# A change to a kernel

A Trainium2 kernel in raw Bass. Each change is traced through the code before it is run; then its result is given, and at the end why.

## The inputs

From the reference program:

~~~python
D_MODEL = 1024
BATCH = 1
SEQ = 1024
DEPTH = 1
DEC_BATCH = 8
DEC_SEQ = 4
PAST_LEN = 8192
PAGE_SIZE = 128
HEAD_DIM = 64
N_HEADS = 8
D_ATTN = N_HEADS * HEAD_DIM
D_CONV = D_MODEL - D_ATTN
CONV_WIDTH = 3
WINDOWS = (128, 512, 2048)
DILATIONS = (1, 4, 16)
MAX_WINDOW = max(WINDOWS)
Q_BLOCK = 128
D_IN = 3 * D_ATTN + 3 * D_CONV
D_FF = -(-8 * D_MODEL // (3 * 256)) * 256
RMS_EPS = 1e-6
ATTN_SCALE = HEAD_DIM ** -0.5
NEG_INF = -1e30
kernel_name = "hymba_longnet_shortconv_step"
_drawn_inputs = setup_inputs
def setup_inputs(seed: int = 0) -> dict:
    key = jax.random.key(seed)
    ks = jax.random.split(key, 16)
    f32 = jnp.float32
    n_buf = min(MAX_WINDOW, PAST_LEN)
    def nrm(k, shape, scale):
        return jax.random.normal(k, shape, f32) * scale
    return {
        'x_prompt': nrm(ks[0], (BATCH, SEQ, D_MODEL), 1.0),
        'x_sample': nrm(ks[1], (DEC_BATCH, DEC_SEQ, D_MODEL), 1.0),
        'state_attn_k': nrm(ks[2], (DEPTH, DEC_BATCH, n_buf, N_HEADS, HEAD_DIM), 1.0),
        'state_attn_v': nrm(ks[3], (DEPTH, DEC_BATCH, n_buf, N_HEADS, HEAD_DIM), 1.0),
        'state_conv': nrm(ks[4], (DEPTH, DEC_BATCH, CONV_WIDTH - 1, D_CONV), 1.0),
        'norm_mix_g': 1.0 + nrm(ks[5], (DEPTH, D_MODEL), 0.01),
        'w_in': nrm(ks[6], (DEPTH, D_MODEL, D_IN), D_MODEL ** -0.5),
        'w_conv': nrm(ks[7], (DEPTH, CONV_WIDTH, D_CONV), CONV_WIDTH ** -0.5),
        'w_out': nrm(ks[8], (DEPTH, D_ATTN + D_CONV, D_MODEL), (D_ATTN + D_CONV) ** -0.5),
        'norm_ffn_g': 1.0 + nrm(ks[9], (DEPTH, D_MODEL), 0.01),
        'w_gate': nrm(ks[10], (DEPTH, D_MODEL, D_FF), D_MODEL ** -0.5),
        'w_up': nrm(ks[11], (DEPTH, D_MODEL, D_FF), D_MODEL ** -0.5),
        'w_down': nrm(ks[12], (DEPTH, D_FF, D_MODEL), D_FF ** -0.5),
        'norm_final_g': 1.0 + nrm(ks[13], (D_MODEL,), 0.01),
    }
def setup_inputs(seed=0):
    import zlib
    import numpy as np
    out = dict(_drawn_inputs(seed))
    spreads = {}
    factors = {'norm_mix_g': 3.827,
     'norm_ffn_g': 39.864,
     'norm_final_g': 30.028,
     'state_attn_k': 2.942,
     'state_attn_v': 3.572}
    for name, (base, spread) in spreads.items():
        noise = np.random.default_rng([zlib.crc32(name.encode()), seed]).standard_normal(out[name].shape)
        drawn = base * np.exp(spread * noise) if base else spread * noise
        out[name] = __import__('jax').numpy.asarray(drawn.astype(out[name].dtype))
    for name, factor in factors.items():
        out[name] = (out[name] * factor).astype(out[name].dtype)
    return out
~~~

## The kernel

This version passes the check below. Parts that the changes do not touch are left out, as marked.

~~~python
from contextlib import ExitStack
import numpy as np
import concourse.bass as bass
from concourse import mybir
F32 = mybir.dt.float32
F32R = mybir.dt.float32r
I32 = mybir.dt.int32
I16 = mybir.dt.int16
ALU = mybir.AluOpType
ACT = mybir.ActivationFunctionType
AX = mybir.AxisListType
P = 128
D = 1024
KT = D // P
# ... lines 15 to 17 left out
TOK = PROMPT + SAMP
# ... lines 19 to 30 left out
QC = TOK // 4
# ... lines 32 to 52 left out
def build(nc, xT, w, gains, taps, conv_state, state_k, state_v, yT, kT, v_out, conv_tail):
    with ExitStack() as ctx:
        def sb(name, shape, dt=F32):
            return ctx.enter_context(nc.sbuf_tensor(name, shape, dt))
        def sem(name):
            return ctx.enter_context(nc.semaphore(name))
        resid = sb("resid", [P, KT * TOK])
        res = resid[:, :].rearrange("p (k t) -> p k t", k=KT)
        ident = sb("ident", [P, P])
        ones = sb("ones", [P, P])
        g_sb = sb("g_sb", [P, 3, KT])
        r_last = sb("r_last", [P, 4, 3])
# ... lines 65 to 147 left out
        sq_part = [region["e"][:, QC * i:QC * i + QC] for i in range(4)]
        ssum_h = [place(("e", 2)), place(("c", 7))]
        wide = [place(at)[:, P * i:P * i + P] for at in (("c", 6), ("b", 15)) for i in range(3)]
# ... lines 151 to 188 left out
        ps = ctx.enter_context(nc.psum_tensor("ps", [P, 8, 512], F32))
# ... lines 190 to 202 left out
        y_out = sem("y_out")
# ... lines 204 to 213 left out
        ss_done = sem("ss_done")
        half_cols, half_spread = sem("half_cols"), sem("half_spread")
        job_done, gate_done = sem("job_done"), sem("gate_done")
        step_done, tile_done = sem("step_done"), sem("tile_done")
        s_scored, s_turned, s_pv, s_chan = sem("s_scored"), sem("s_turned"), sem("s_pv"), sem("s_chan")
        scored, turned, pv_done = sem("scored"), sem("turned"), sem("pv_done")
        sq_done, root, hi_done = sem("sq_done"), sem("root"), sem("hi_done")
        row_copied, val_copied, h_copied, conv_hi = sem("row_copied"), sem("val_copied"), sem("h_copied"), sem("conv_hi")
        s_exped, s_copied = sem("s_exped"), sem("s_copied")
        exped, act_copied, mix_hi, v_kept = sem("exped"), sem("act_copied"), sem("mix_hi"), sem("v_kept")
        h_sq = sem("h_sq")
        half_hi, half_root = sem("half_hi"), sem("half_root")
        p1_kept, u2_kept, p7_kept, silu1, silu2 = (sem(n) for n in ("p1_kept", "u2_kept", "p7_kept", "silu1", "silu2"))
        down_high, last_sq = sem("down_high"), sem("last_sq")
        dve_chain = sem("dve_chain")
        half_mean, half_rec, half_broad = sem("half_mean"), sem("half_rec"), sem("half_broad")
        mean_sq, y_done, last_done = sem("mean_sq"), sem("y_done"), sem("last_done")
        kept, own_put = sem("kept"), sem("own_put")
        c_used, b_used, tail_done = sem("c_used"), sem("b_used"), sem("tail_done")
        s_biased, s_weighed, s_kept, s_mixed = sem("s_biased"), sem("s_weighed"), sem("s_kept"), sem("s_mixed")
        biased, rec_done = sem("biased"), sem("rec_done")
        dve_copied, mixed, mix_lo = sem("dve_copied"), sem("mixed"), sem("mix_lo")
        h_done, h_ss = sem("h_done"), sem("h_ss")
        last_summed, last_mean, last_root, last_rec, last_broad, last_spread = (
            sem(n) for n in ("last_summed", "last_mean", "last_root", "last_rec", "last_broad", "last_spread"))
        t_made, gate1, gate2, up2, hidden1, hidden2, dve_lo = (
# ... lines 240 to 245 stand in the diff
        def half(h):
            return slice(HT * h, HT * (h + 1))
        def quarter(c):
            return slice(QC * c, QC * (c + 1))
        def two_banks(b):
            return ps[:, b:b + 2, 0:QC]
        def slots(pos, n=1):
            return slice(512 * (pos % SLOTS), 512 * (pos % SLOTS) + 512 * n)
        w_hi_row, w_lo_row = (t[:, :, :].rearrange("p r n -> p (r n)") for t in (w_hi, w_lo))
        def raw(what, f):
            return raws[LOAD[what, f] % RAWS]
        def raw_ready(eng, what, f):
            eng.wait_ge(raw_in[LOAD[what, f] % RAWS], 16 * (LOAD[what, f] // RAWS + 1))
        def split_ready(eng, key):
            if key in DVE_LOWS:
                eng.wait_ge(dve_split, DVE_LOWS.index(key) + 1)
            else:
                eng.wait_ge(half_split, LO_NO[key])
        def half_unit(f, product):
            if f == 0:
                return raw("gate" if product == "G" else "up", f)
            g, u = raw("gate", f), raw("up", f)
            return {"P1": g[:, 0:512], "P2": g[:, 512:1024], "P6": t2, "P7": u[:, 0:512], "P5": t1,
                    "P4": g[:, 512:1024], "P3": u[:, 512:1024]}[product]
        def half_slots(f, product):
            return slots(POS[f, product], 1 if f else 2)
# ... lines 272 to 306 left out
        def out_half(product, m):
            n, h = {"P1": (m, 0), "P2": (m, 0), "P6": (m, 1), "P4": (m, 1), "P5": (m + 4, 1), "P7": (m + 4, 1),
                    "P3": (m + 4, 0)}[product]
            return res[:, n, half(h)].rearrange("p (x t) -> p x t", x=2)
# ... lines 311 to 317 left out
        def _(sp):
# ... lines 319 to 323 left out
            sp.dma_start(g_sb[:, :, :], gains).then_inc(x_in[0], 16)
            sp.dma_start(res[:, 0, :], xT[:, 0, :]).then_inc(x_in[0], 16)
            sp.dma_start(w_stage[:, 0, 0:256], w[0][:, 0:256]).then_inc(part_in, 16)
            sp.dma_start(res[:, 1, :], xT[:, 1, :]).then_inc(x_in[1], 16)
            sp.dma_start(w_stage[:, 0, 256:1024], w[0][:, 256:1024]).then_inc(w_in[0], 16)
            for k in range(2, KT):
                sp.dma_start(res[:, k, :], xT[:, k, :]).then_inc(x_in[k], 16)
# ... lines 331 to 418 left out
            sp.dma_start(conv_tail, tail_sb[:, :, :]).then_inc(y_out, 16)
            for k in range(KT):
                sp.dma_start(res[:, k, :], xT[:, k, :]).then_inc(x_in[k], 16)
            for u in range(OUT0 + 3 + STAGE, FFN0):
                unit(u)
            sp.wait_ge(y_out, 16)
# ... lines 425 to 500 left out
            load_down(3)
            split_ready(sp, (FT - 1, "P4"))
            load_down(4)
            load_down(5)
            split_ready(sp, (FT - 1, "P3"))
            load_down(6)
            load_down(7)
            load_hidden("a22", 0)
            sp.wait_ge(gate_done, GATE_NO[FT - 1, "P2"])
            load_hidden("a11", 1)
            sp.wait_ge(gate_done, GATE_NO[FT - 1, "P6"])
            load_hidden("a21", 0)
            load_hidden("a22", 1)
            load_hidden("a21", 1)
            sp.wait_ge(gate_done, GATE_NO[FT - 1, "P5"])
            load_hidden("a11", 2)
            load_hidden("a21", 2)
            for s in range(DOWN_RAWS, DOWN_RAWS + 4):
                load_down(s)
            store_hidden(0, FT - 1)
            store_hidden(1, FT - 1)
            sp.wait_ge(h_out[1][1], 16 * HK)
            load_hidden("a22", 2)
            for s in range(DOWN_RAWS + 4, DOWN_RAWS + 10):
                load_down(s)
            sp.wait_ge(h_out[0][1], 16 * HK)
            for piece in range(3):
# ... lines 528 to 538 stand in the diff
            chain(pool.memset(ident[:, :], 0.0))
            pool.memset(ones[:, :], 1.0).then_inc(made, 1)
            chain(pool.affine_select(out=ident[:, :], in_=ident[:, :], compare_op=ALU.not_equal, fill=1.0,
                                     base=0, pattern=[[-1, P]], channel_multiplier=1))
            def split(u, slot, stage, arrived, released, hi=None, lo=None):
                pool.wait_ge(w_in[stage], arrived)
                if released is not None:
                    pool.wait_ge(job_done, released)
                    pool.tensor_tensor(gate_cell[:, 0:1], ones[:, 0:1], ones[:, 0:1], ALU.mult)
                hi, lo = (w_hi[:, slot, :], w_lo[:, slot, :]) if hi is None else (hi, lo)
                pool.tensor_copy(hi, w_stage[:, stage, :]).then_inc(w_split, 1)
                pool.wait_ge(w_split, 2 * u + 1)
                pool.tensor_tensor(lo, w_stage[:, stage, :], f32(hi), ALU.subtract).then_inc(w_split, 1)
            def straight(u):
                if QK_UNITS < u < CONV0:
                    split(u, None, u % STAGE, 16 * (u // STAGE + 1), None, v_hi[u - QK_UNITS], v_lo[u - QK_UNITS])
                    return
                before = u - 2 * RING if CONV0 <= u < CONV0 + 2 else u - RING
                if u == CONV0 + 2:
                    before = QK_UNITS
                if u in (OUT0 + 3, OUT0 + 4):
                    split(u, None, u % STAGE, 16 * (u // STAGE + 1), None, *late_units[u - OUT0 - 3])
                    return
                if u >= OUT0 + 5:
                    split(u, u - OUT0 - 5, u % STAGE, 16 * (u // STAGE + 1), jobs_through(u - 5))
                    return
                split(u, u % RING, u % STAGE, 16 * (u // STAGE + 1), jobs_through(before) if u >= RING else None)
# ... lines 566 to 592 left out
            def spread_reciprocals(t):
# ... lines 594 to 599 left out
                pool.tensor_copy(recip[t % 4].rearrange("p (h d) -> p h d", h=2),
                                 row_rec[:, x:x + 2].unsqueeze(2).broadcast_to([P, 2, HD])).then_inc(spread, 1)
# ... lines 602 to 625 left out
            def down_lows(s):
                for x, (source, (hi, lo)) in enumerate(((down_words(s), down_weights(s)), (down_source(s), down_moving(s)))):
# ... lines 628 to 646 left out
            def second_hidden(f):
                pool.wait_ge(silu2, f + 1)
                pool.wait_ge(up2, f)
                pool.tensor_tensor(b2, b2, b3, ALU.mult).then_inc(hidden2, 1)
# ... lines 651 to 656 left out
            weight_low(1, "P1")
            weight_low(1, "P2")
            last_weight_sum(1)
            weight_low(1, "P7")
            weight_low(2, "P1")
            weight_low(1, "P4")
            weight_low(1, "P6")
            weight_low(1, "P3")
            second_hidden(1)
            last_weight_sum(2)
            weight_low(2, "P5")
            weight_low(2, "P4")
            weight_low(2, "P3")
            for f in range(2, FT):
                if f > 2:
                    weight_low(f, "P3")
                if f == FT - 1:
                    for step in range(POOL_STEPS - 1):
                        down_lows(step)
                    second_hidden(f)
                    down_lows(POOL_STEPS - 1)
                else:
                    weight_low(f + 1, "P1")
                    weight_sums(f + 1)
                    weight_low(f + 1, "P2")
                    last_weight_sum(f + 1)
                    for product in ("P6", "P7", "P5"):
# ... lines 684 to 689 stand in the diff
                pe.wait_ge(w_split, 2 * u + 2)
            def three_pass(out, unit_slot, k, wcols, rhs_hi, rhs_lo, first, last):
                hi, lo = w_hi[:, unit_slot, wcols], w_lo[:, unit_slot, wcols]
                pe.matmul(out, hi, rhs_hi, start=first, stop=False)
                pe.matmul(out, hi, rhs_lo, start=False, stop=False)
                return pe.matmul(out, lo, rhs_hi, start=False, stop=last)
            def tile_job(bank, c, slot):
                for k in range(KT):
                    mm = three_pass(ps[:, bank, 0:CH], slot, k, slice(P * k, P * k + P),
                                    act_hi[:, k, cols(c)], act_lo[:, k, cols(c)], k == 0, k == KT - 1)
                mm.then_inc(job_done, 1)
            pe.wait_ge(made, 1)
            pe.wait_ge(part_split, 2)
            for k in range(KT):
                if k == 2:
                    unit_ready(0)
                pe.wait_ge(raw_lo, k + 1)
                for c in range(NC):
                    mm = three_pass(ps[:, IN_BANK + c, 0:CH], 0, k, slice(P * k, P * k + P),
                                    act_hi[:, k, cols(c)], act_lo[:, k, cols(c)], k == 0, k == KT - 1)
                    if k == KT - 1:
                        mm.then_inc(job_done, 1)
            def first_sum(c):
                if c < 2:
                    pe.wait_ge(sq_added, KT - 1)
                else:
                    pe.wait_ge(mean_sq, 1)
                pe.matmul(ps[:, c % 2, 0:CH], ones[:, :], ssum[:, cols(c)], start=True, stop=True).then_inc(ss_done, 1)
            def column_sums():
                pe.wait_ge(mean_sq, 2)
                for tt in range(VT):
                    m = P if tt < VT - 1 else SAMP
                    mm = pe.matmul(ps[0:m, 1, tt:tt + 1], ssum[:, P * tt:P * tt + m], ones[:, 0:1], start=True, stop=True)
# ... lines 723 to 747 left out
            def sample_turn(b):
                first, own = SAMP * (1 - b), KEYS * b
                pe.wait_ge(s_exped, b + 1)
                for i in range(KBLK):
                    mm = pe.transpose(ps[:, i // 4, P * (i % 4):P * (i % 4) + P],
                                      s_row[:, first + P * i:first + P * i + P], ident[:, :])
                pe.transpose(ps[0:SAMP, 1, 384:512], s_row[:, own:own + SAMP], ident[:, :]).then_inc(s_turned, 1)
# ... lines 755 to 794 left out
            def scores(t):
# ... lines 796 to 804 left out
                for x, half in enumerate(sorted(score_halves(t))):
# ... lines 806 to 811 left out
            def turn(t, second=(False, True), heads=(0, 1, 2)):
                for f in range(fills_through(t - 1), fills_through(t)):
# ... lines 814 to 819 left out
                    if h == 2:
                        u = t // 2 - 1
                        pe.wait_ge(spread, 2 * u + 2)
                        for x in range(2):
                            mm = pe.transpose(ps[:, 4 + f % 3, P * x:P * x + P], recip[(2 * u + x) % 4], ident[:, :])
# ... lines 825 to 827 left out
                    for k in range(nk):
                        mm = pe.transpose(ps[:, 4 + f % 3, P * k:P * k + P],
                                          prow(t, h)[:, P * (k0 + k):P * (k0 + k) + P], ident[:, :])
# ... lines 831 to 851 left out
            def out_job(j):
# ... lines 853 to 863 left out
                out = ps[:, j % OUT_BANKS, 0:QC]
                for i, k in enumerate((4, 5, 6, 7, 0, 1, 2, 3)):
# ... lines 866 to 868 left out
                    wk, tk = slice(P * k, P * k + P), quarter(c)
# ... lines 870 to 948 left out
            def last_columns(q):
# ... lines 950 to 952 left out
                for i, o in enumerate(HALF_TILES):
                    at = QC * (q % 2) + o
                    mm = pe.matmul(ps[:, COLUMN_BANK[q], i:i + 1], ssum_h[q // 2][:, at:at + P], ones[:, 0:1],
                                   start=True, stop=True)
                mm.then_inc(last_summed, 1)
            def keep_busy(times):
                pe.wait_ge(last_mean, 2)
                for _ in range(times):
                    pe.matmul(ps[:, 0, 0:P], ones[:, :], ones[:, :], start=True, stop=True)
            def final_columns():
                pe.wait_ge(last_ss, 21)
                for i, o in enumerate(HALF_TILES):
                    pe.matmul(ps[:, 1 + 2 * i, 0:1], ssum_h[1][:, QC + o:QC + o + P], ones[:, 0:1], start=True, stop=False)
                keep_busy(2)
                pe.wait_ge(last_sq, 24)
                for i, o in enumerate(HALF_TILES):
                    mm = pe.matmul(ps[:, 1 + 2 * i, 0:1], sq_part[3][:, o:o + P], ones[:, 0:1], start=False, stop=True)
                mm.then_inc(last_summed, 1)
                keep_busy(7)
            def last_rows(q):
                pe.wait_ge(last_broad, 3 * q + 3)
                if q == 1:
                    pe.wait_ge(down_put, TILES[6] + 3)
                for i, o in enumerate(HALF_TILES):
                    mm = pe.transpose(ps[:, ROW_BANK[q], o:o + P], wide[3 * (q % 2) + i], ident[:, :])
                mm.then_inc(last_spread, 1)
            def half_columns(h):
                pe.wait_ge(h_ss, HALF_END[h])
                for x in range(2):
                    for i, o in enumerate(HALF_TILES):
                        at = HT * h + QC * x + o
                        mm = pe.matmul(ps[:, 4, 3 * x + i:3 * x + i + 1], ssum_o[:, at:at + P], ones[:, 0:1],
                                       start=True, stop=True)
                mm.then_inc(half_cols, 1)
            def half_rows(h):
                pe.wait_ge(half_broad, 6 * h + 6)
                for x in range(2):
                    for i, o in enumerate(HALF_TILES):
                        mm = pe.transpose(ps[:, RSTD_BANK[h] + x, o:o + P], wide_h[:, 3 * x + i, :], ident[:, :])
# ... lines 992 to 998 left out
            def plain_job(product):
# ... lines 1000 to 1012 left out
                for x in range(2):
                    out, tk = ps[:, bank + x, 0:QC], slice(QC * x, QC * x + QC)
# ... lines 1015 to 1027 left out
            def gate_job(f, product):
# ... lines 1029 to 1060 left out
                for x in range(2):
                    out, tk = ps[:, bank + x, 0:QC], slice(QC * x, QC * x + QC)
# ... lines 1063 to 1070 left out
            def bank_free(i, m):
# ... lines 1072 to 1081 left out
                if DOWN_PRODUCTS[i] == "P7" and m == 0:
                    pe.wait_ge(last_done, KT)
            def down_tile(s, m, x):
# ... lines 1085 to 1087 left out
                out, wk, tk = ps[:, 2 * m + x, 0:QC], slice(P * m, P * m + P), slice(QC * x, QC * x + QC)
# ... lines 1089 to 1122 left out
                down_product(i)
            first_pass(4)
            for k in range(HK):
                for m in range(4):
                    mm = down_tile(4 * HK + k, m, 1)
                    if k == HK - 1:
                        mm.then_inc(tile_done, 1)
                if k < HK - 1:
                    mm.then_inc(step_done, 1)
                if k == 3:
                    last_columns(0)
                if k == 6:
                    last_rows(0)
            down_product(5)
            first_pass(6)
            for m in range(4):
                for k in range(HK):
                    mm = down_tile(6 * HK + k, m, 1)
                    if (m, k) == (0, 3):
                        last_columns(1)
                    if (m, k) == (0, 8):
                        last_columns(2)
                    if (m, k) == (1, 6):
                        last_rows(2)
                mm.then_inc(tile_done, 1)
                if m == 0:
                    last_rows(1)
            final_columns()
            last_rows(3)
        @block.scalar
        def _(act):
            def copy(out, in_):
                return act.activation(out, in_, ACT.Copy)
            def take_root(c):
                act.wait_ge(mean_sq, c + 1)
                act.activation(r_in[:, cols(c)], r_in[:, cols(c)], ACT.Sqrt).then_inc(root, 1)
            def combo_high(which, y, k, made):
                act.wait_ge(y_done, made)
                copy(which[0][:, k, :], y[:, k, :]).then_inc(hi_done, 1)
            def raw_high(k):
                act.wait_ge(x_in[k], 16 if k else 32)
                act.activation(act_hi[:, k, :], res[:, k, :], ACT.Copy, scale=g_sb[:, 0, k:k + 1]).then_inc(raw_hi, 1)
            def raw_square(k):
                if k >= 3:
                    act.wait_ge(sq_added, k - 2)
                act.activation(sq[k % 2] if k else ssum, res[:, k, :], ACT.Square).then_inc(sq_done, 1)
            for k in range(KT):
                raw_high(k)
            raw_square(0)
            act.wait_ge(w_in[1], 16)
            act.wait_ge(w_split, 2)
            copy(w_hi[:, 1, :], w_stage[:, 1, :]).then_inc(w_split, 1)
            for k in range(1, KT):
                raw_square(k)
            for c in range(NC):
                take_root(c)
            act.wait_ge(col_mean, 1)
            act.activation(r_col[:, :], r_col[:, :], ACT.Sqrt).then_inc(col_root, 1)
            act.wait_ge(col_rec, 1)
# ... lines 1182 to 1198 left out
            def sample_turned(b):
# ... lines 1200 to 1202 left out
                copy(s_turn[:, 0:4, :], ps[:, 0, :].rearrange("p (i r) -> p i r", i=4)).then_inc(s_copied, 1)
                copy(s_turn[:, 4:7, :], ps[:, 1, 0:384].rearrange("p (i r) -> p i r", i=3)).then_inc(s_copied, 1)
                copy(s_turn[0:SAMP, 7, :], ps[0:SAMP, 1, 384:512]).then_inc(s_copied, 1)
            def conv_high(p):
                act.wait_ge(b_used, NC * p + NC)
                copy(pair_hi[:, p, :], acc_c).then_inc(conv_hi, 1)
# ... lines 1209 to 1220 left out
            def turned_copies(t, sums):
                for f in range(fills_through(t - 1), fills_through(t)):
                    if copies(f)[0] == 0 and (FILLS[f][1] == 2) == sums:
# ... lines 1224 to 1229 left out
                        copy(*fill_tiles(f)).then_inc(act_copied, 1)
            def mixed_high(u):
                g, q = u // 4, 256 * (u % 4)
                act.wait_ge(mixed, u + 1)
                copy(act_hi[:, g, q:q + 256], o_mixed[u % 2]).then_inc(mix_hi, 1)
# ... lines 1235 to 1250 left out
            def square(j):
# ... lines 1252 to 1258 left out
                act.activation(ps[:, 5, 0:QC], res[:, n, quarter(c)], ACT.Square).then_inc(h_sq, 1)
            def bank_of(f):
                return 6 if f % 2 else 2
            def keep_p1(f):
# ... lines 1263 to 1265 left out
                copy(b1[f % 2], two_banks(bank_of(f))).then_inc(p1_kept, 1)
            def keep_u2(f):
                act.wait_ge(gate_done, GATE_NO[f, "P6"])
                act.wait_ge(h_out[1][(f - 1) % 2], 16 * ((f - 1) // 2 + 1))
                copy(b2, two_banks(bank_of(f))).then_inc(u2_kept, 1)
            def keep_p7(f):
# ... lines 1272 to 1274 left out
                copy(b3, two_banks(0)).then_inc(p7_kept, 1)
# ... lines 1276 to 1290 left out
            def weight_high(f, product):
# ... lines 1292 to 1298 left out
                copy(w_hi_row[:, half_slots(f, product)], half_unit(f, product)).then_inc(half_hi, 1)
            def down_highs(s):
# ... lines 1301 to 1315 left out
                copy(down_weights(s)[0], down_words(s)).then_inc(down_high, 1)
# ... lines 1317 to 1320 left out
                copy(down_moving(s)[0], down_source(s)).then_inc(down_high, 1)
# ... lines 1322 to 1324 left out
            def half_wide(h):
# ... lines 1326 to 1328 left out
                for i in range(3):
                    act.activation(wide_h[:, i, :], ones[:, :], ACT.Copy, scale=r_half[:, h, i:i + 1]).then_inc(half_broad, 1)
# ... lines 1331 to 1410 left out
            down_highs(0)
            down_highs(1)
            keep_p7(FT - 1)
            down_highs(2)
            down_highs(3)
            silu_second(FT - 1)
            down_highs(4)
            down_highs(5)
            def late_square(h, m):
                act.wait_ge(down_put, (TILES[4] - 4, TILES[6] - 4)[h] + m + 1)
                if h == 0 and m == 0:
                    for i in range(2):
                        act.wait_ge(h_out[0][i], 16 * HK)
                        act.wait_ge(h_out[1][i], 16 * HK)
                if m == 3:
                    act.wait_ge(last_ss, 11 * h + 1)
                elif h:
                    act.wait_ge(last_ss, 11)
                act.activation(sq_half[m % 2] if m else ssum_h[h], res[:, 4 + m, half(h)], ACT.Square).then_inc(last_sq, 1)
            def part_square(q, m):
                act.wait_ge(down_put, PART_PUT[q] + m + 1)
                act.wait_ge(last_ss, 11 * (q // 2) + 3 + (m + 1 if q % 2 else 0))
                act.activation(sq_part[m], res[:, m, quarter(q)], ACT.Square).then_inc(last_sq, 1)
            def last_roots(q):
                act.wait_ge(last_mean, q + 1)
                act.activation(r_last[:, q, :], r_last[:, q, :], ACT.Sqrt).then_inc(last_root, 1)
            def last_wide(q):
# ... lines 1438 to 1444 stand in the diff
                down_highs(step)
                for h, m in LATE_BEHIND.get(step, []):
                    late_square(h, m)
                if step == 48:
                    act.activation(r_last[:, 3, 0:1], ones[:, 0:1], ACT.Sqrt)
                if step == 49:
                    for m in range(4):
                        part_square(0, m)
                for m in PARTS_BEHIND.get(step, []):
                    part_square(1, m)
                if step == 57:
                    last_roots(0)
                if step == 58:
                    last_wide(0)
            for m in range(4):
                part_square(2, m)
            last_roots(1)
            last_wide(1)
            part_square(3, 0)
            last_roots(2)
            last_wide(2)
            for m in range(1, 4):
# ... lines 1467 to 1472 stand in the diff
            def count_steps(out, age, age_n, n_i, a, b, scale):
                yield chain(dve.tensor_scalar(n_i, age_n, 3, None, ALU.bitwise_and))
                yield chain(dve.tensor_scalar(b, n_i, 0.0, None, ALU.is_equal))
                yield chain(dve.scalar_tensor_tensor(a, age, 512.0, b, ALU.is_le, ALU.mult))
                yield chain(dve.scalar_tensor_tensor(a, age, 128.0, a, ALU.is_le, ALU.add))
                yield chain(dve.tensor_scalar(n_i, age_n, 15, None, ALU.bitwise_and))
                yield chain(dve.tensor_scalar(b, n_i, 0.0, None, ALU.is_equal))
                yield chain(dve.scalar_tensor_tensor(b, age, 2048.0, b, ALU.is_le, ALU.mult))
                yield chain(dve.tensor_tensor(a, a, b, ALU.add))
                yield chain(dve.scalar_tensor_tensor(a, age, 0.0, a, ALU.is_ge, ALU.mult))
                yield chain(dve.tensor_scalar(b, a, 0.0, MASKED * scale, ALU.is_equal, ALU.mult))
                yield chain(dve.tensor_scalar(out, a, 2.0, LN2 * scale, ALU.is_equal, ALU.mult))
                yield chain(dve.tensor_tensor(out, out, b, ALU.add))
                yield chain(dve.tensor_scalar(b, a, 3.0, LN3 * scale, ALU.is_equal, ALU.mult))
                yield chain(dve.tensor_tensor(out, out, b, ALU.add))
            def row_constants():
                chain(dve.tensor_scalar(row_i[:, 1:2], row_i[:, 0:1], 3, None, ALU.arith_shift_right))
                chain(dve.tensor_scalar(row_i[:, 2:3], row_i[:, 1:2], 3, None, ALU.bitwise_and))
                chain(dve.tensor_scalar(row_i[:, 3:4], row_i[:, 0:1], 7, None, ALU.bitwise_and))
                chain(dve.tensor_copy(row_f[:, 1:4], row_i[:, 1:4]))
                chain(dve.tensor_scalar(slope_i[:, :], row_f[:, 3:4], -2.0 ** 23, 129 * 2.0 ** 23, ALU.mult, ALU.add))
                chain(dve.tensor_scalar(slope_n[:, :], slope_i[:, :].bitcast(F32), -1.0, None, ALU.mult))
                chain(dve.tensor_scalar(head_mask[:, :, :], head_i, row_f[:, 3:4], None, ALU.is_equal))
                chain(dve.tensor_scalar(sel_t[:, :], col_i[:, :], row_f[:, 1:2], None, ALU.is_equal))
            def key_steps():
                token, turn = row_f[:, 1:2], row_f[:, 2:3]
                own = key_age.rearrange("p (n k) -> p n k", k=SAMP)[:, 0:30:29, :]
# ... lines 1500 to 1503 left out
                yield chain(dve.scalar_tensor_tensor(own, own, 1.0, ok, ALU.add, ALU.mult))
# ... lines 1505 to 1507 left out
                yield chain(dve.scalar_tensor_tensor(key_bias, key_age, slope_n[:, 0:1], key_bias, ALU.mult, ALU.add))
# ... lines 1509 to 1512 left out
            def mean_square(c):
                dve.wait_ge(ss_done, c + 1)
                dve.tensor_scalar(r_in[:, cols(c)], ps[:, c % 2, 0:CH], 1.0 / D, EPS, ALU.mult, ALU.add).then_inc(mean_sq, 1)
            def half_means(h):
                dve.wait_ge(half_cols, h + 1)
                dve.tensor_scalar(r_half[:, h, :], ps[:, 4, 0:6], 1.0 / D, EPS, ALU.mult, ALU.add).then_inc(half_mean, 1)
            def half_reciprocals(h):
# ... lines 1520 to 1524 left out
                for i in range(3, 6):
                    dve.tensor_scalar(wide_h[:, i, :], ones[:, :], r_half[:, h, i:i + 1], None, ALU.mult).then_inc(half_broad, 1)
            def normal(out, k, kk, h):
                dve.wait_ge(half_spread, h + 1)
                dve.scalar_tensor_tensor(out[:, k, :].rearrange("p (x t) -> p x t", x=2),
                                         res[:, kk, half(h)].rearrange("p (x t) -> p x t", x=2), g_sb[:, 1, kk:kk + 1],
                                         two_banks(RSTD_BANK[h]), ALU.mult, ALU.mult).then_inc(y_done, 1)
# ... lines 1532 to 1537 left out
            def raw_low(k):
                dve.wait_ge(raw_hi, k + 1)
                dve.scalar_tensor_tensor(act_lo[:, k, :], res[:, k, :], g_sb[:, 0, k:k + 1], f32(act_hi[:, k, :]),
                                         ALU.mult, ALU.subtract).then_inc(raw_lo, 1)
# ... lines 1542 to 1549 left out
            def column_rstd():
                dve.wait_ge(col_root, 1)
                dve.reciprocal(r_col[:, :], r_col[:, :]).then_inc(col_rec, 1)
                chain(dve.tensor_tensor(r_in2, r_in, r_in, ALU.mult))
# ... lines 1554 to 1563 left out
            def put_own(m):
# ... lines 1565 to 1567 left out
                dve.tensor_copy(k_ring[m % 2][:, :, KEYS * b:KEYS * b + SAMP],
                                k_s[:, hp, :].unsqueeze(1).broadcast_to([P, 4, SAMP])).then_inc(own_put, 1)
            def row_out(j):
# ... lines 1571 to 1573 left out
                dve.tensor_tensor(out32[:, j % OUT_RING, :], ps[:, IN_BANK + j % 6, 0:CH], r_in[:, cols(QK_ORDER[j][1])],
                                  ALU.mult).then_inc(row_copied, 1)
# ... lines 1576 to 1578 left out
            dve.tensor_scalar(r_col[:, 0:VT - 1], ps[:, 1, 0:VT - 1], 1.0 / D, EPS, ALU.mult, ALU.add)
            dve.tensor_scalar(r_col[0:SAMP, VT - 1:VT], ps[0:SAMP, 1, VT - 1:VT], 1.0 / D, EPS, ALU.mult, ALU.add
# ... lines 1581 to 1631 left out
            def sample_weighed(b):
# ... lines 1633 to 1635 left out
                dve.scalar_tensor_tensor(o_b, ps[:, 2, :], s_rec[:, b:b + 1],
                                         head_mask[:, :, :].rearrange("p h d -> p (h d)"), ALU.mult,
                                         ALU.mult).then_inc(s_weighed, 1)
# ... lines 1639 to 1642 left out
            def conv_gated(p):
                for c in range(NC):
                    cj = 9 * p + c
                    dve.wait_ge(job_done, QK_JOBS + V_JOBS + cj + 1)
                    dve.tensor_tensor(h_c[:, cols(c)], ps[:, conv_bank(cj), 0:CH], r_in2[:, cols(c)],
                                      ALU.mult).then_inc(h_copied, 1)
                for c in range(NC):
# ... lines 1650 to 1653 left out
                    if c < NC - 1:
                        dve.tensor_tensor(u_c[:, 2 + CH * c:2 + CH * c + CH], gate, h_c[:, cols(c)],
                                          ALU.mult).then_inc(c_used, 1)
                    else:
                        n = CH - SAMP
                        chain(dve.tensor_tensor(u_c[:, 2 + CH * c:2 + PROMPT], gate[:, 0:n], h_c[:, CH * c:PROMPT], ALU.mult))
                        dve.tensor_tensor(u_s[:, :, 2:6], gate[:, n:CH].rearrange("p (b t) -> p b t", b=NB),
                                          h_c[:, PROMPT:].rearrange("p (b t) -> p b t", b=NB),
                                          ALU.mult).then_inc(c_used, 1)
                chain(dve.tensor_copy(u_s[:, :, 0:2], cst_sb[:, p, :, :]))
                dve.wait_ge(c_used, NC * p + NC)
            def conv_taps(p):
# ... lines 1666 to 1668 left out
                for k in range(3):
                    w_k = taps_sb[:, p, k:k + 1]
                    for acc, u in ((acc_c[:, 0:PROMPT], u_c[:, k:k + PROMPT]), (acc_s, u_s[:, :, k:k + NT])):
                        if k == 0:
                            chain(dve.tensor_scalar(acc, u, w_k, None, ALU.mult))
                        else:
                            chain(dve.scalar_tensor_tensor(acc, u, w_k, acc, ALU.mult, ALU.add))
                chain(dve.tensor_tensor(acc_c, acc_c, r_in, ALU.mult))
# ... lines 1677 to 1679 left out
            def conv_out(p, c):
                cj = 9 * p + 2 * NC + c
                dve.wait_ge(job_done, QK_JOBS + V_JOBS + cj + 1)
                dve.tensor_tensor(acc_c[:, cols(c)], ps[:, conv_bank(cj), 0:CH], acc_c[:, cols(c)],
                                  ALU.mult).then_inc(b_used, 1)
            def head_bias(g, h):
                chain(dve.scalar_tensor_tensor(bias_h[h][g % 2], age_i[:, :], -8.0 * SLOPE[2 * g + h], count8,
                                               ALU.mult, ALU.add))
# ... lines 1688 to 1706 left out
            def mixed_out(u):
                dve.wait_ge(pv_done, u + 1)
                dve.wait_ge(act_copied, copies(rec_fill(u))[1])
                dve.tensor_tensor(o_mixed[u % 2], ps[:, 7, 0:256], o_mixed[u % 2], ALU.mult).then_inc(mixed, 1)
# ... lines 1711 to 1775 left out
            def add_product(j):
# ... lines 1777 to 1779 left out
                dve.tensor_tensor(res[:, n, quarter(c)], ps[:, j % OUT_BANKS, 0:QC], res[:, n, quarter(c)],
                                  ALU.add).then_inc(h_done, 1)
            def add_squares(j):
                n, c = OUT_ORDER[j]
                dve.wait_ge(h_sq, j + 1)
                if n == 0:
                    dve.tensor_copy(ssum_o[:, quarter(c)], ps[:, 5, 0:QC]).then_inc(h_ss, 1)
                else:
                    dve.wait_ge(h_ss, OUT_ORDER.index((n - 1, c)) + 1)
                    dve.tensor_tensor(ssum_o[:, quarter(c)], ps[:, 5, 0:QC], ssum_o[:, quarter(c)], ALU.add
# ... lines 1790 to 1802 left out
            def first_hidden(f):
                dve.wait_ge(gate_done, GATE_NO[f, "P3" if f else "U1"])
                dve.wait_ge(silu1, f + 1)
                dve.tensor_tensor(b1[f % 2], two_banks(6 if f % 2 else 2), b1[f % 2], ALU.mult).then_inc(hidden1, 1)
            def plain_hidden():
                dve.wait_ge(gate_done, GATE_NO[0, "U2"])
                dve.wait_ge(silu2, 1)
                dve.tensor_tensor(b2, two_banks(2), b2, ALU.mult).then_inc(hidden2, 1)
# ... lines 1811 to 1857 left out
            def down_lows(s):
                for x, (source, (hi, lo)) in enumerate(((down_words(s), down_weights(s)), (down_source(s), down_moving(s)))):
                    dve.wait_ge(down_high, 2 * AT[s] + x + 1)
                    dve.tensor_tensor(lo, source, f32(hi), ALU.subtract).then_inc(down_low, 1)
            def put_down(i, m):
                dve.wait_ge(tile_done, TILES[i] + m + 1)
                out = out_half(DOWN_PRODUCTS[i], m)
                dve.tensor_tensor(out, two_banks(2 * m), out, ALU.add).then_inc(down_put, 1)
            def put_part(q, m):
                dve.wait_ge(tile_done, PART_PUT[q] + m + 1)
                out = res[:, m, quarter(q)]
                dve.tensor_tensor(out, ps[:, 2 * m + q % 2, 0:QC], out, ALU.add).then_inc(down_put, 1)
            def add_late_square(h, m):
                dve.wait_ge(last_sq, 12 * h + m + 1)
                if m > 1:
                    dve.wait_ge(last_ss, 11 * h + m - 1)
                dve.tensor_tensor(ssum_h[h], ssum_h[h], sq_half[m % 2], ALU.add).then_inc(last_ss, 1)
            def add_part_square(q, m):
                h = q // 2
                dve.wait_ge(last_sq, 12 * h + 4 + 4 * (q % 2) + m + 1)
                dve.wait_ge(last_ss, 11 * h + 3 + 4 * (q % 2) + m)
                at = ssum_h[h][:, QC * (q % 2):QC * (q % 2) + QC]
                dve.tensor_tensor(at, at, sq_part[m], ALU.add).then_inc(last_ss, 1)
            def last_means(q):
                dve.wait_ge(last_summed, q + 1)
                sums = ps[:, 1:6:2, 0] if q == 3 else ps[:, COLUMN_BANK[q], 0:3]
                dve.tensor_scalar(r_last[:, q, :], sums, 1.0 / D, EPS, ALU.mult, ALU.add).then_inc(last_mean, 1)
            def last_reciprocals(q):
                dve.wait_ge(last_root, q + 1)
                dve.reciprocal(r_last[:, q, :], r_last[:, q, :]).then_inc(last_rec, 1)
# ... lines 1888 to 1894 stand in the diff
                    dve.scalar_tensor_tensor(res[:, k, quarter(q)], res[:, k, quarter(q)], g_sb[:, 2, k:k + 1],
                                             ps[:, ROW_BANK[q], 0:QC], ALU.mult, ALU.mult).then_inc(last_done, 1)
            for j in range(COLUMNS_BEHIND + 1):
                add_product(j)
                add_squares(j)
            half_means(0)
            half_reciprocals(0)
            for j in range(COLUMNS_BEHIND + 1, ROWS_BEHIND + 1):
                add_product(j)
                add_squares(j)
            for y, a, first in ((y11, A11, 0), (y12, A12, 4)):
                normal(y, 0, first, 0)
                normal(y, 1, first + 1, 0)
                combo_low(first, y, a, 0)
                normal(y, 2, first + 2, 0)
                combo_low(first, y, a, 1)
                normal(y, 3, first + 3, 0)
                combo_low(first, y, a, 2)
                combo_low(first, y, a, 3)
                if first == 0:
                    add_product(ROWS_BEHIND + 1)
                    add_squares(ROWS_BEHIND + 1)
            for j in range(ROWS_BEHIND + 2, OUT_JOBS):
                add_product(j)
                add_squares(j)
            half_means(1)
# ... lines 1921 to 1989 left out
            for n in range(POOL_STEPS + HK, DOWN_STEPS):
# ... lines 1991 to 2008 left out
                if step == 57:
                    last_means(0)
                if step == 58:
                    last_reciprocals(0)
                if step == 60:
                    last_normals(0, range(KT))
                    for m in range(4):
                        put_part(1, m)
            for m in range(4):
                put_part(2, m)
            for m in range(4):
                add_part_square(2, m)
            last_means(1)
            last_reciprocals(1)
            put_part(3, 0)
            last_means(2)
            last_normals(1, range(2))
            last_reciprocals(2)
            last_normals(1, range(2, KT))
            add_part_square(3, 0)
            last_normals(2, range(4))
            put_part(3, 1)
            add_part_square(3, 1)
            last_normals(2, range(4, KT))
            put_part(3, 2)
            add_part_square(3, 2)
# ... lines 2035 to 2041 stand in the diff
    def __call__(self, ins):
        ins.then_inc(self.sem, 1)
        self.n += 1
        self.eng.wait_ge(self.sem, self.base + self.n)
    def loop(self, it, per, turns):
        self.base, self.per, self.turns = it * per, per, turns
        return self.n
    def end(self, start):
        assert self.n - start == self.per, (self.n - start, self.per)
        self.base, self.n = 0, start + self.per * self.turns
QK_ORDER = [(n, c) for n in range(QK_UNITS) for c in range(NC)]
OUT_ORDER = [(n, c) for c in range(4) for n in (0, 1)] + [(2, c) for c in range(4)] + [
    (n, c) for h in range(2) for n in range(3, OUT_UNITS) for c in (2 * h, 2 * h + 1)]
OUT_JOBS = len(OUT_ORDER)
HALF_END = [max(j for j, (n, c) in enumerate(OUT_ORDER) if c // 2 == h) + 1 for h in range(2)]
COLUMNS_BEHIND, ROWS_BEHIND = HALF_END[0] + 1, HALF_END[0] + 3
RSTD_BANK = [6, 0]
HALF_TILES = [0, P, QC - P]
CONV_RING = 5
OUT_RING = 4
IN_BANK = 2
STEPS = 4 * KT
FIRST_KEYS_BEHIND = [1, 2]
SCORES_BEHIND = [0, 1, 4, 7]
LATE_SCORES_BEHIND = [4, 4, 9, 12]
VALUES_BEHIND = [3, 5, 7, 9, 10, 11, 13]
LATE_VALUES_BEHIND = [19, 20, 21, 22, 23, 25, 26]
# ... lines 2069 to 2075 left out
LOAD = {what: i for i, what in enumerate(LOADS)}
# ... lines 2077 to 2079 left out
def lay_out():
    pos, splits = 0, []
    for i, what in enumerate(ORDER):
# ... lines 2083 to 2095 left out
    HI_NO.update({key: i + 1 for i, key in enumerate(splits)})
    LO_NO.update({key: i + 1 for i, key in enumerate(k for k in splits if k not in DVE_LOWS)})
# ... lines 2098 to 2121 left out
RING_NO = {x: r for r, x in enumerate(RING_STEPS)}
def step_order():
    out = []
    for i, product in enumerate(DOWN_PRODUCTS):
# ... lines 2126 to 2131 left out
AT = {x: n for n, x in enumerate(STEP_ORDER)}
# ... lines 2133 to 2136 left out
COLUMN_BANK, ROW_BANK = [0, 0, 2], [2, 4, 6, 2]
# ... lines 2138 to 2195 left out
def weight_units(w_in, w_out, w_gate, w_up, w_down):
    def tile(w, c):
        return w[:, c:c + P].reshape(KT, P, P).transpose(1, 0, 2).reshape(P, 1024)
    def wide(w, c, quarter):
        return w[256 * quarter:256 * quarter + 256, c:c + 512].reshape(2, P, 512).transpose(1, 0, 2).reshape(P, 1024)
    units = [tile(w_in, P * n) for n in range(8)]
    units += [wide(w_in, 2 * DA, quarter) for quarter in range(4)]
# ... lines 2203 to 2212 left out
def kernel(x_prompt, x_sample, state_attn_k, state_attn_v, state_conv, norm_mix_g, w_in, w_conv, w_out,
# ... lines 2214 to 2229 left out
    outs = {"yT": (P, KT, TOK), "kT": (4, P, TOK), "v": (TOK, DA), "conv_tail": (P, 4, 18)}
# ... lines 2231 to 2244 left out
~~~

## The check

Each version is built for the chip and then run in the instruction-level simulator with its race detector on. The run must end, and the outputs must be finite and agree with the reference within bounds. A version can fail by a data race, a semaphore race, a deadlock, NaN or inf, wrong values, a read of memory that it has not written, or a refusal by the build. The simulator fills memory that was never written with NaN and refuses most reads of bytes that still belong to an earlier tile.

## Change 1, to the kernel above

~~~diff
--- before.py
+++ after.py
@@ -240,6 +240,7 @@
             sem(n) for n in ("t_made", "gate1", "gate2", "up2", "hidden1", "hidden2", "dve_lo"))
         w_sums, act_sums, down_low, down_put = sem("w_sums"), sem("act_sums"), sem("down_low"), sem("down_put")
         last_ss = sem("last_ss")
+        row_moved, last_scaled, pool_done = sem("row_moved"), sem("last_scaled"), sem("pool_done")
         block = ctx.enter_context(nc.Block())
         def cols(c):
             return slice(CH * c, CH * (c + 1))
@@ -528,11 +529,19 @@
                 load_hidden("a12", piece)
             for s in range(DOWN_RAWS + 10, DOWN_STEPS):
                 load_down(s)
-            for q in range(4):
+            for q in range(3):
                 for k in range(KT):
                     sp.wait_ge(last_done, KT * q + k + 1)
                     sp.dma_start(yT[:, k, quarter(q)], res[:, k, quarter(q)]).then_inc(y_out, 16)
-            sp.wait_ge(y_out, 16 * (4 * KT + 1))
+            for k in (0, 1, 6, 2, 3, 7):
+                if k > 5:
+                    sp.wait_ge(pool_done, k - 5)
+                else:
+                    sp.wait_ge(last_done, 3 * KT + k + 1)
+                sp.dma_start(yT[:, k, quarter(3)], res[:, k, quarter(3)]).then_inc(y_out, 16)
+            sp.wait_ge(last_done, 3 * KT + 5)
+            sp.dma_start(yT[:, 4:6, quarter(3)], res[:, 4:6, quarter(3)]).then_inc(y_out, 16)
+            sp.wait_ge(y_out, 16 * 4 * KT)
         @block.gpsimd
         def _(pool):
             chain = Chain(pool, pool_chain)
@@ -684,6 +693,14 @@
                         weight_low(f + 1, product)
                     second_hidden(f)
                     weight_low(f + 1, "P4")
+            pool.wait_ge(last_sq, 16)
+            for k in range(4, KT):
+                pool.tensor_scalar(res[:, k, quarter(3)], res[:, k, quarter(3)], g_sb[:, 2, k:k + 1], None, ALU.mult
+                                   ).then_inc(last_scaled, 1)
+            pool.wait_ge(row_moved, 1)
+            for k in (6, 7):
+                pool.wait_ge(last_scaled, k - 3)
+                pool.tensor_tensor(res[:, k, quarter(3)], res[:, k, quarter(3)], sq_part[0], ALU.mult).then_inc(pool_done, 1)
         @block.tensor
         def _(pe):
             def unit_ready(u):
@@ -1438,7 +1455,7 @@
                 act.wait_ge(last_rec, q + 1)
                 if q > 1:
                     act.wait_ge(last_spread, q - 1)
-                for i in range(2 if q == 3 else 3):
+                for i in range(1 if q == 3 else 3):
                     act.activation(wide[3 * (q % 2) + i], ones[:, :], ACT.Copy, scale=r_last[:, q, i:i + 1]).then_inc(last_broad, 1)
             for n in range(SLOTS, DOWN_STEPS):
                 step = STEP_ORDER[n]
@@ -1467,6 +1484,8 @@
                 part_square(3, m)
             last_roots(3)
             last_wide(3)
+            act.wait_ge(last_spread, 4)
+            copy(sq_part[0], ps[:, ROW_BANK[3], 0:QC]).then_inc(row_moved, 1)
         @block.vector
         def _(dve):
             chain = Chain(dve, dve_chain)
@@ -1888,7 +1907,8 @@
                 if q == 3:
                     dve.wait_ge(last_rec, 4)
                     dve.wait_ge(last_spread, 2)
-                    dve.tensor_scalar(wide[5], ones[:, :], r_last[:, 3, 2:3], None, ALU.mult).then_inc(last_broad, 1)
+                    for i in (1, 2):
+                        dve.tensor_scalar(wide[3 + i], ones[:, :], r_last[:, 3, i:i + 1], None, ALU.mult).then_inc(last_broad, 1)
             def last_normals(q, ks):
                 dve.wait_ge(last_spread, q + 1)
                 for k in ks:
@@ -2035,7 +2055,11 @@
             put_part(3, 3)
             last_means(3)
             last_reciprocals(3)
-            last_normals(3, range(KT))
+            last_normals(3, range(4))
+            dve.wait_ge(last_scaled, 2)
+            pair = res[:, 4:6, quarter(3)]
+            dve.tensor_tensor(pair, ps[:, ROW_BANK[3], 0:QC].unsqueeze(1).broadcast_to([P, 2, QC]), pair, ALU.mult
+                              ).then_inc(last_done, 1)
 class Chain:
     def __init__(self, eng, sem):
         self.eng, self.sem, self.base, self.n = eng, sem, 0, 0
~~~

### Trace

1. Hunks in order.
 - Three semaphores are added: `row_moved`, `last_scaled`, `pool_done`.
 - SP: quarters 0 to 2 are stored as before. Quarter 3 is stored as k = 0, 1, 6, 2, 3, 7, then rows 4:6 in one DMA. The final `y_out` wait becomes `16 * 4 * KT`.
 - Pool: waits `last_sq` 16, scales rows 4 to 7 of `res` quarter 3 by `g_sb[:, 2, k]`, then multiplies rows 6 and 7 by `sq_part[0]`.
 - ACT `last_wide`: for q == 3 it makes one tile instead of two.
 - ACT tail: waits `last_spread` 4 and copies PSUM bank `ROW_BANK[3]` into `sq_part[0]`.
 - DVE `last_reciprocals(3)`: makes `wide[4]` and `wide[5]` instead of `wide[5]` only.
 - DVE tail: `last_normals(3, range(4))`, then one paired multiply over rows 4:6 that reads the same PSUM bank.

2. `y_out` count. The conv tail adds 16, quarters 0 to 2 add 24 × 16, the six single rows 96, the pair 16. The sum is 16 + 384 + 96 + 16 = 512, and `16 * 4 * KT` = 512. The wait is the full total, so no partial count can meet it.

3. `last_done` count. q = 0..2 gives 24, `last_normals(3, range(4))` gives 25 to 28, the pair gives 29. SP waits 25, 26, 27, 28 for k = 0..3 and `3 * KT + 5` = 29 for the pair. For k = 6, 7 it waits `pool_done` 1 and 2. All values are reached.

4. Is `last_sq` 16 enough for Pool to overwrite rows 4 to 7 of quarter 3? The DVE waits fix the numbering: `12 * h + m + 1` for late squares and `12 * h + 4 + 4 * (q % 2) + m + 1` for parts. Half 0 is thus 1 to 12, late squares of h = 1 are 13 to 16, quarter 2 is 17 to 20, quarter 3 is 21 to 24. Count 16 means `late_square(1, 3)` has finished reading `res[:, 7, half(1)]`. Each late square first waits `down_put` at `TILES[6] - 4 + m + 1`, the puts of product 5. Later puts are `put_part(2, m)` and `put_part(3, m)`, which write `res[:, m, ...]` with m = 0..3. Rows 4 to 7 therefore have no later put on DVE, and the part squares read only rows 0 to 3. `last_normals(2, ...)` touches quarter 2, a different column range. The Pool write is ordered behind the DVE puts and the ACT reads.

5. Pool operands. `res`, `g_sb` and `sq_part[0]` are all in SBUF, so Pool's lack of a PSUM path is respected. `g_sb[:, 2, k:k + 1]` is a [P, 1] operand loaded under `x_in[0]`, which ACT waited for in `raw_high(0)`, long before `last_sq`. The scaling is in place on one row at a time. The second pass waits `last_scaled` 3 and then 4, the counts of rows 6 and 7 themselves, so Pool's own read after write is fenced.

6. The pair on DVE waits `last_scaled` 2, rows 4 and 5. Pool's instruction completes when all eight cores have signalled, so the count covers the whole row. Operands: PSUM [P, 264] repeated to [P, 2, 264] and SBUF `pair` [P, 2, 264]. Only one input is in PSUM, which is allowed. The product res · g · rstd is the same up to rounding.

7. `last_broad`. `last_rows(3)` waits 12. For q = 3, ACT now adds 1 and DVE 2, three as before. Could a DVE increment for q = 3 help meet `last_rows(2)`'s 9? DVE first needs `last_rec` 4, which needs `last_root` 4; ACT issues that root after `last_wide(2)`, so 9 comes first from q = 0..2.
 `wide[4]` was read by `last_rows(1)`; `dve.wait_ge(last_spread, 2)` stands before the new loop. ACT's `wide[3]` has `last_spread` q − 1 = 2. Both slots are free when written.

8. `sq_part[0]` as the copy's target. Its last writer is `part_square(3, 0)` on ACT, its last reader `add_part_square(3, 0)` on DVE, which raises `last_ss` from 18 to 19. `last_spread` 4 comes from `last_rows(3)`, after `final_columns` waited `last_ss` 21. The overwrite is ordered through PE. `final_columns` reads `sq_part[3]` only. Pool waits `row_moved` 1 before it reads. This closes.

9. Deadlock? Pool's last block waits only on ACT and itself. ACT's copy waits on PE, PE on `last_broad` 12 from ACT and DVE, and neither of those waits on Pool before its increment. DVE's pair waits on `last_scaled`, which needs only `last_sq` 16. No cycle.

10. PSUM banks at the tail. `ROW_BANK` is `[2, 4, 6, 2]`, so `last_rows(3)` writes bank 2, columns 0:264, all 128 partitions, and increments `last_spread` to 4. Who acts on that value?
 - DVE: `dve.wait_ge(last_spread, q + 1)` with q = 3, then four `scalar_tensor_tensor` instructions reading `ps[:, ROW_BANK[3], 0:QC]`, then the pair reading it again.
 - ACT: `act.wait_ge(last_spread, 4)`, then `copy(sq_part[0], ps[:, ROW_BANK[3], 0:QC])`.
 Before the change only DVE read this bank here. Is there a wait between the two engines? `row_moved` is awaited by Pool alone. The DVE tail waits `last_scaled` 2, which Pool raises before it waits `row_moved`, so this gives no order either. ACT waits on no `last_done`. Both engines are released by the same increment and read bank 2, quadrants 0 to 3, together.

11. Does read against read count? By bytes alone, two reads do not conflict. The Trainium skill's PSUM page says otherwise for banks: ScalarE and VectorE on one bank and quadrant at once raise `PSUM_COLLISION`, with read against read measured too, and colliding readers mostly get wrong data. Its rule is to guard by bank × quadrant. The overlap here is by construction: a common release, five DVE reads, and the ACT read beginning with them. The check names a PSUM bank conflict among data races; whether its detector counts two reads is the open point.

12. Weighing. Counts, slot reuse, Pool's in-place scaling and the outputs' order all close. The one fault left is the unordered ACT and DVE reading of bank 2 after `last_spread` 4, which nothing printed separates. The forecast is a PSUM bank conflict reported as a data race; if the detector ignores pairs of reads, the version passes.

Verdict before the run: it fails with a data race (chance of passing: 45 in 100).

### Result

The version failed with a data race.

~~~text
PsumBankConflict: PSUM bank conflict (core 0): Activation READ(ps) and the earlier DVE READ(ps) both use PSUM bank 2, partitions 0-31, and nothing orders them: the earlier instruction is DVE instruction #980 and engine Activation is only synchronized with DVE instructions through #975.
Prior Instruction I-15679 : DVE TensorTensor wait:S[last_scaled]>=2 out=[dt.float32@resid_set+5016:[[8448, 128], [1056, 2], [1, 264]]] in=[dt.float32@ps_set+1024:[[4096, 128], [0, 2], [1, 264]], dt.float32@resid_set+5016:[[8448, 128], [1056, 2], [1, 264]]] op=AluOpType.mult  update:S[last_done]++1
Current Instruction I-13556 : ACT Activation wait:S[last_spread]>=4 out=[dt.float32@evac_set:[[2112, 128], [1, 264]]] in=[dt.float32@ps_set+1024:[[4096, 128], [1, 264]], 0, 1, 0] func=ActivationFunctionType.Copy  update:S[row_moved]++1
~~~

## Trying a fix

Step 10 found this: DVE #980 is the pair multiply, and the ACT `copy` into `sq_part[0]` is ordered only through DVE #975. All five DVE reads of bank 2 must be ordered with that copy; making DVE wait for `row_moved` keeps Pool's share concurrent.

~~~diff
--- before.py
+++ after.py
@@ -2056,4 +2056,5 @@
             last_means(3)
             last_reciprocals(3)
+            dve.wait_ge(row_moved, 1)
             last_normals(3, range(4))
             dve.wait_ge(last_scaled, 2)
~~~

The wait stands before all five DVE reads of bank 2, so the ACT copy completes first. That copy needs `last_spread` 4, hence `last_broad` 12, whose DVE increments come from `last_reciprocals(3)`, earlier in DVE order, so no cycle arises. `row_moved` is raised once and every waiter asks for 1. The remaining risk is a second fault behind this one, such as Pool's access to `sq_part[0]`; steps 5 and 8 support its ordering. Chance of passing: 90 in 100.

The patched version passed the check.

The run confirms that one wait closes the conflict, though not on a chip, where the patched version was not run. The patch cures the fault: `dve.wait_ge(row_moved, 1)` puts the ACT read before the five DVE reads. It gives up their overlap with the copy. An ACT wait for `last_done` at `3 * KT + 5` would also separate them, but would hold Pool's two multiplies back until the pair is done.

## Why change 1 failed

The deciding rule is in the message and on the Trainium skill's PSUM page: two engines may not use one bank and quadrant unordered, reads included. In the passing kernel only DVE read this bank after `last_rows(3)`.

The hazard is real on trn2: the page measured ScalarE-read with VectorE-read raising `PSUM_COLLISION` when the two streams overlap, with colliding readers mostly getting wrong data. This kernel was not run there.

The trace in hindsight. The forecast was right, and step 10 decided it. The result names the last of the five DVE reads against the copy. Step 11's open point, "whether its detector counts two reads", is settled: it does, by bank and partitions 0-31. One sentence of step 11 is false: the check as printed names a data race but does not name a PSUM bank conflict among data races; it is the result that files the conflict so. The numbering of `last_sq` in step 4 rests on printed DVE waits, but its "puts of product 5" rests on `TILES`, whose lines are left out. The patched version passed with Pool's scaling and multiplies, the paired multiply and the order of the stores unchanged.

To carry over. When a change gives a second engine an access to a PSUM bank and quadrant that another engine also accesses, look for a wait, or a chain of waits through other engines, that orders the two; on trn2 they collide when they overlap, even where both only read.
